# A change to a kernel

A Trainium2 kernel in raw Bass for eight cores. Each change is traced through the code before it is run; then its result is given, and at the end why.

## The inputs

From the reference program:

~~~python
D_MODEL = 2048
BATCH = 4
SEQ = 2048
DEPTH = 1
HEAD_DIM = 64
ATTN_SCALE = HEAD_DIM ** -0.5
SWA_Q_HEADS = 16
SWA_KV_HEADS = 2
SWA_WINDOW = 128
SWA_BLOCK = 128
MOBA_HEADS = 16
MOBA_BLOCK = 256
MOBA_TOPK = 3
MOBA_Q_CHUNK = 16
N_GROUPS = 4
EXPERTS_PER_GROUP = 4
N_EXPERTS = N_GROUPS * EXPERTS_PER_GROUP
D_EXPERT = 512
TOPK_IN_GROUP = 2
EPS = 1e-6
SWA_Q_DIM = SWA_Q_HEADS * HEAD_DIM
SWA_KV_DIM = SWA_KV_HEADS * HEAD_DIM
MOBA_DIM = MOBA_HEADS * HEAD_DIM
IN_COLS = SWA_Q_DIM + 2 * SWA_KV_DIM + 3 * MOBA_DIM + 2 * D_MODEL
kernel_name = "hybrid_swa_moba_hier_moe"
def setup_inputs(seed: int = 0) -> dict:
    key = jax.random.key(seed)
    ks = jax.random.split(key, 20)
    nrm = lambda k, shape, fan: jax.random.normal(k, shape, jnp.float32) * fan ** -0.5
    gain = lambda k, n: 1.0 + 0.1 * jax.random.normal(k, (n,), jnp.float32)
    return {
        "x": jax.random.normal(ks[0], (BATCH, SEQ, D_MODEL), jnp.float32),
        "g_mix": gain(ks[1], D_MODEL),
        "w_in": nrm(ks[2], (D_MODEL, IN_COLS), D_MODEL),
        "q_norm_swa": gain(ks[3], HEAD_DIM),
        "k_norm_swa": gain(ks[4], HEAD_DIM),
        "sinks": jax.random.normal(ks[5], (SWA_Q_HEADS,), jnp.float32),
        "q_norm_moba": gain(ks[6], HEAD_DIM),
        "k_norm_moba": gain(ks[7], HEAD_DIM),
        "w_up_swa": nrm(ks[8], (SWA_Q_DIM, D_MODEL), SWA_Q_DIM),
        "w_up_moba": nrm(ks[9], (MOBA_DIM, D_MODEL), MOBA_DIM),
        "w_out": nrm(ks[10], (D_MODEL, D_MODEL), D_MODEL),
        "g_ffn": gain(ks[11], D_MODEL),
        "w_router_group": nrm(ks[12], (D_MODEL, N_GROUPS), D_MODEL),
        "w_router_expert": nrm(ks[13], (N_GROUPS, D_MODEL, EXPERTS_PER_GROUP), D_MODEL),
        "w_gate_e": nrm(ks[14], (N_EXPERTS, D_MODEL, D_EXPERT), D_MODEL),
        "w_up_e": nrm(ks[15], (N_EXPERTS, D_MODEL, D_EXPERT), D_MODEL),
        "w_down_e": nrm(ks[16], (N_EXPERTS, D_EXPERT, D_MODEL), D_EXPERT),
    }
~~~

## The kernel

This version passes the check below. Parts that the changes do not touch are left out, as marked.

~~~python
import numpy as np
import ml_dtypes
from collections import Counter
from contextlib import ExitStack
import concourse.bass as bass
import concourse.mybir as mybir
from concourse.bass_utils import run_bass_kernel_spmd
F32 = mybir.dt.float32
BF16 = mybir.dt.bfloat16
U8 = mybir.dt.uint8
I32 = mybir.dt.int32
ALU = mybir.AluOpType
AF = mybir.ActivationFunctionType
AX = mybir.AxisListType
NPBF = ml_dtypes.bfloat16
D = 2048
NOWN = 1024
NKV = 2048
EPS = 1e-6
SCALE = 0.125
BIG = 32768.0
IN_COLS = 8448
# ... lines 23 to 29 stand in the diff
        self.passed = dict(passed or {})
    def wait_ge(self, sem, count):
        if count > self.passed.get(id(sem), 0):
            self.engine.wait_ge(sem, count)
            self.passed[id(sem)] = count
    def branch(self):
        return Waits(self.engine, self.passed)
def _split3(a):
    a = a.astype(np.float64)
    hi = a.astype(NPBF)
    r = a - hi.astype(np.float64)
    mid = r.astype(NPBF)
    r = r - mid.astype(np.float64)
    lo = r.astype(NPBF)
    return hi, mid, lo
def _const_tables():
    c = {}
    c["ident_bf"] = np.eye(128, dtype=np.float32).astype(NPBF)
    c["ident_f"] = np.eye(128, dtype=np.float32)
    bd = np.zeros((128, 128), np.float32)
    bd[:64, :64] = 1.0 / 64
    bd[64:, 64:] = 1.0 / 64
    c["bd64"] = bd.astype(NPBF)
    k = np.arange(128)[:, None].astype(np.float64)
    q = np.arange(128)[None, :].astype(np.float64)
    da = q - k
    da = np.where(da >= 0, da, 1e9)
    db = q + 128 - k
    db = np.where(db < 128, db, 1e9)
    c["dsw"] = np.concatenate([db, da], axis=1).astype(np.float32)
    c["mneg"] = np.where(q >= k, 0.0, -1e9).astype(NPBF)
    i = np.arange(NOWN)
    tq = (512 * (i // 256) + i % 256 - 768).astype(np.float64)
    tk = np.concatenate([tq - 256, tq])
    tabq = np.zeros((16, 6, NOWN), NPBF)
    tabk = np.zeros((16, 14, NKV), NPBF)
    ind = (np.arange(NKV)[None, :] // 256 == np.arange(8)[:, None]).astype(np.float32)
    for h in range(16):
        s = SLOPES[h]
        a = _split3(-s * tq / SCALE)
        b = _split3(s * tk / SCALE)
        for i in range(3):
            tabq[h, i] = a[i]
            tabq[h, 3 + i] = 1.0
            tabk[h, 8 + i] = 1.0
# ... lines 75 to 81 stand in the diff
def _percore_tables(hf):
    pb = np.full((128, 8, 8), -1e30, np.float32)
    for t in range(8):
        own = t // 2
        for n in range(8):
            if n == 4 + own:
                pb[:, t, n] = 1e30
            elif n < 4 and n <= own and (hf == 1 or n >= 1):
                pb[:, t, n] = 0.0
            elif 4 <= n < 4 + own:
                pb[:, t, n] = 0.0
    pv = np.full((128, 1), float(hf), np.float32)
# ... lines 94 to 98 left out
NR = 9
def attention_plan():
# ... lines 101 to 125 left out
    def load_wcols(c0):
        load = n["wload"]
        n["wload"] += 1
        put("load_w", load=load, slice=c0 // 128, jobs=slot_jobs[load % 4])
# ... lines 130 to 175 left out
    def fm_job(slot, half, lo, width, gain, outs, after=None):
        st = {}
        tiles = [1, 3, 5, 7] if half == "edge" else [(8 if half == "own" else 0) + t for t in range(lo // 128, (lo + width) // 128)]
        def step(k0):
            def fn():
                if k0 == 0:
                    st.update(new_job())
                slot_jobs[slot[0] % 4] = st["job"] + 1
                put("proj", k0=k0, job=st["job"], bank=st["bank"], free=st["free"], load=slot[0], half=half, lo=lo, width=width,
# ... lines 185 to 210 left out
    def finish_block(b, last_pv, branch, p, cols, parity, sink):
        def ln():
            put("den_ln", b=b, pv=last_pv, parity=parity, sink=sink)
        def mult():
            put("attn_out", b=b, branch=branch, p=p, cols=cols, parity=parity)
        ends.append((b, ln))
        ends.append((b, mult))
# ... lines 218 to 240 left out
    def swa_q_jobs(p):
        slot = []
        def ld():
            slot.append(load_wcols(C_QA + p * 128))
# ... lines 245 to 247 left out
        for h in range(2):
            jobs.append(fm_job(slot, "own", h * 512, 512, 0, [(("QS", p % 2, 0, h * 512), 0, 128)]))
# ... lines 250 to 279 left out
    def gate_steps(p):
        def g1():
            flush_to(pushed[0])
            put("gate", p=p, kmean=n["kmean"], hn=max(hn_of[("QA", 2 * (p % 2))], hn_of[("QA", 2 * (p % 2) + 1)]), free=bank2_free[0])
# ... lines 284 to 410 left out
    todo = [(pos, st) for pos, job in todo for st in flatten([job])]
# ... lines 412 to 458 left out
ROUTE_DGL, ROUTE_MASK, ROUTE_DSL, ROUTE_ALL = 4, 22, 26, 39
def output_plan():
# ... lines 461 to 469 left out
    def load_wo(slot):
        if wo_seq:
            cg = wo_seq.pop(0)
            n["load%d" % slot] += 1
            slot_of[cg] = slot
            put("load_wo", slot=slot, cg=cg, mm=n["mm"])
# ... lines 476 to 512 left out
    for pas, (t_lo, t_hi) in enumerate(((0, 4), (4, 6), (6, 8))):
        nb = 8 if pas == 0 else 4
        for ci in range(8):
            cg = (ci + (0, 5, 2)[pas]) % 8
            slot = slot_of[cg]
            for t in range(t_lo, t_hi):
# ... lines 519 to 521 left out
                put("wo", slot=slot, loads=n["load%d" % slot], t=t, cg=cg, bank=bank, no=no, free=free(bank))
# ... lines 523 to 528 left out
            if ci < 5:
                load_wo(slot)
# ... lines 531 to 549 left out
def routed_plan():
# ... lines 551 to 563 left out
    def gather(G):
        for k in range(16):
            b, free = pair()
            put("gather", G=G, k=k, bank=b, free=free)
            bank_free[b] = [("X_act" if k % 2 == 0 else "X_dve", 8 * G + k // 2 + 1)]
        b, free = pair()
        put("slot_w", G=G, bank=b, free=free)
        bank_free[b] = [("slot_w", G + 1)]
    def onehot_turn(G):
        b, free = pair()
        put("onehot_turn", G=G, bank=b, free=free)
        bank_free[b] = [("O_act", G + 1), ("O_dve", G + 1)]
# ... lines 576 to 583 left out
    def gateup(x):
        for fp in range(2):
            for u in range(2):
                for f in range(2):
                    i = n["slice"]
                    n["slice"] += 1
                    for lo in (0, 8):
                        put("gateup", x=x, fp=fp, u=u, f=f, lo=lo, slice=i, loaded=slice_loaded(i))
                        if combq:
                            combine(*combq.pop(0))
            put("hidden", x=x, fp=fp)
# ... lines 595 to 609 left out
    put("onehot", G=0)
# ... lines 611 to 613 left out
    for G in range(4):
        for e4 in range(4):
            x = G * 4 + e4
            gateup(x)
            assert not combq
            if e4 == 0 and G > 0:
                onehot_turn(G)
            if e4 == 2 and G < 3:
                put("onehot", G=G + 1)
            if e4 == 3 and G < 3:
                gather(G + 1)
            down(x)
    return plan, start
def build_program():
    nc = bass.Bass("TRN2", target_bir_lowering=False)
    es = ExitStack()
    def din(name, shape, dt):
        return nc.dram_tensor(name, list(shape), dt, kind="ExternalInput").ap()
    xs = din("xs", [NKV, D], F32)
    win_d = din("win", [66, 128, 2048], F32)
    wv_d = din("wv", [4, 128, 4096], F32)
    wup_d = din("wup", [16, 128, 2048], F32)
    wo_d = din("wo", [8, 128, 4096], F32)
    w_r = din("w_r", [D, 32], F32)
    wexp_d = din("wexp", [192, 128, 2048], F32)
# ... lines 639 to 645 stand in the diff
    sinks_bc = din("sinks_bc", [128, 16], F32)
    ident_bf_d = din("ident_bf", [128, 128], BF16)
    ident_f_d = din("ident_f", [128, 128], F32)
    bd64_d = din("bd64", [128, 128], BF16)
    dsw_d = din("dsw", [128, 256], F32)
    mneg_d = din("mneg", [128, 128], BF16)
    tabq_d = din("tabq", [16, 6, NOWN], BF16)
    tabk_d = din("tabk", [16, 14, NKV], BF16)
    pastbias_d = din("pastbias", [128, 64], F32)
    pvcol_d = din("pvcol", [128, 1], F32)
    y = nc.dram_tensor("y", [NOWN, D], F32, kind="ExternalOutput").ap()
    y_v = y.rearrange("(t p) d -> p t d", p=128)
    xs_own = xs[NOWN:NKV, :].rearrange("(t p) d -> p t d", p=128)
    arena = es.enter_context(nc.sbuf_tensor("arena", [128, ARENA], U8))
    psum = es.enter_context(nc.psum_tensor("psum", [128, 4096], F32))
    def PS(b, lo=0, hi=512):
        return psum[:, b * 512 + lo:b * 512 + hi]
    def PSB(b, lo=0, hi=1024):
        return psum[:, b * 512:(b + 1) * 512].bitcast(BF16)[:, lo:hi]
    class Region:
# ... lines 666 to 669 left out
        def alloc(self, shape, dt, at=None):
            nb = {F32: 4, BF16: 2, I32: 4}[dt]
            n = int(np.prod(shape[1:])) * nb
            n32 = (n + 31) // 32 * 32
            off = self.off if at is None else at
            assert off + n32 <= self.size, (off, n32, self.size)
            if at is None:
                self.off += n32
            v = arena[:, self.base + off:self.base + off + n].bitcast(dt)
            if len(shape) == 3:
                v = v.rearrange("p (a b) -> p a b", b=shape[2])
            return v
    CONST_SZ = 7680
    R1_SZ = 65536
    R2_SZ = 32768
    RC = Region(0, CONST_SZ)
    R1 = Region(CONST_SZ, R1_SZ)
    R2 = Region(CONST_SZ + R1_SZ, R2_SZ)
    R3 = Region(CONST_SZ + R1_SZ + R2_SZ, ARENA - CONST_SZ - R1_SZ - R2_SZ)
    ident_bf = RC.alloc([128, 128], BF16)
# ... lines 690 to 696 stand in the diff
    pvcol = RC.alloc([128, 1], F32)
    pastbias = RC.alloc([128, 64], F32)
    dsw = RC.alloc([128, 256], F32)
    Tsw = [RC.alloc([128, 256], F32) for _ in range(2)]
    mneg = RC.alloc([128, 128], BF16)
    ss1 = RC.alloc([128, 16], F32)
    ln1 = RC.alloc([128, 16], F32)
    rs1 = RC.alloc([128, 16], F32)
    const_loads = [(ident_bf, ident_bf_d), (ident_f, ident_f_d), (bd64, bd64_d), (gcols, gcols_d), (expsink, sinks_bc),
                   (pvcol, pvcol_d), (pastbias, pastbias_d), (dsw, dsw_d), (mneg, mneg_d), (ustrict, ustrict_d), (iota, iota_d)]
    ALL_CONST = 16 * len(const_loads)
    hTp = R1.alloc([128, 16, 1024], BF16)
# ... lines 709 to 738 left out
    xt = [R2.alloc([128, D], F32, at=i * 8192) for i in range(3)] + [R3.alloc([128, D], F32, at=off_KA + 4096)]
    gbc = R2.alloc([128, D], F32, at=3 * 8192)
    xn = [R3.alloc([128, D], BF16, at=off_KA - 8192 + i * 4096) for i in range(2)]
    junk = R3.alloc([128, D], BF16, at=off_KA)
    by_name = {"QA": QA, "KA": KA, "KS": KS, "QS": QS}
    gslot = [[R3.alloc([128, 16, 128], BF16, at=(i * 2 + j) * 4096) for j in range(2)] for i in range(2)]
    upair = [R3.alloc([128, 16, 128], BF16, at=16384 + i * 4096) for i in range(2)]
    uslot = [[upair[i][:, j * 8:j * 8 + 8, :] for j in range(2)] for i in range(2)]
    x1 = R1.alloc([128, 8, D], F32, at=0)
    R3.reset(24576)
    sga = [R3.alloc([128, 512], F32) for _ in range(2)]
    sgb = [R3.alloc([128, 512], F32) for _ in range(2)]
    tmul = [R3.alloc([128, 512], F32) for _ in range(2)]
    off_merged = R3.off
    mergedT = R3.alloc([128, 16, 1024], BF16)
    off_wo = R3.off
    woslot = [R3.alloc([128, 16, 256], BF16) for _ in range(2)]
    woslot.append(R3.alloc([128, 16, 256], BF16, at=16384))
    ring = [R3.alloc([128, 2048], BF16, at=i * 4096) for i in range(NR)]
    assert NR * 4096 <= off_merged
    R2.reset()
# ... lines 760 to 766 stand in the diff
    P = R3.alloc([128, 8, 256], BF16)
    hid = [R3.alloc([128, 4, 256], BF16) for _ in range(2)]
    off_hidend = R3.off
    R3.reset(off_wo + 2 * 8192)
    wr_sb = R3.alloc([128, 16, 32], F32)
    LT = [R3.alloc([128, 128], F32) for _ in range(2)]
    L_all = R3.alloc([128, 8, 32], F32)
    assert R3.off <= off_wo + 3 * 8192
    R3.reset(off_hidend)
    sg = [R3.alloc([128, 512], F32) for _ in range(2)]
    comb = R3.alloc([128, 8, 16], F32)
    Mb = R3.alloc([128, 8, 16], BF16)
    pos = R3.alloc([128, 8, 16], BF16)
# ... lines 780 to 788 left out
    rt_small = [R3.alloc([128, 8, 16], F32, at=off_hidend - 4096 + i * 512) for i in range(7)]
    assert R3.off <= R3.size, (R3.off, R3.size)
    gbc2 = R3.alloc([128, D], F32, at=7 * 4096)
    h2f = [h2[:, 4:6, :].rearrange("p a b -> p (a b)").bitcast(F32), R3.alloc([128, D], F32, at=0),
           R3.alloc([128, D], F32, at=off_X), R3.alloc([128, D], F32, at=off_X + 8192)]
    h2Tf = [h2[:, 6:8, :].rearrange("p a b -> p (a b)").bitcast(F32).rearrange("p (a b) -> p a b", b=128),
            R3.alloc([128, 16, 128], F32, at=8192), R3.alloc([128, 16, 128], F32, at=off_X + 16384),
            R3.alloc([128, 16, 128], F32, at=off_X + 24576)]
    h2T = R3.alloc([128, 16, 1024], BF16, at=off_X)
    hidT = R3.alloc([128, 4, 1024], BF16, at=off_Y)
# ... lines 799 to 802 left out
    sem = {}
# ... lines 804 to 814 left out
    signals("proj", "norm_square", "norm_sum", "norm_ln", "norm_exp", "norm_out", "kmean", "v_out", "sv_out")
    signals("sinks", "table", "score", "exp", "table_mult", "pv", "den_ln", "den_exp", "attn_out")
    signals("ones", "kmean_bf", "gate_mm", "gate_add", "gate_max", "sel", "sel_stage", "sel_turn", "sel_out")
    signals("gate_proj", "sigmoid", "gate_mult", "merged")
    signals("wo_mm", "x1_add", "h2_sum", "h2_ln", "h2_rs", "h2_scaled", "h2_turn", "h2T_act", "h2T_dve", "h2_bf",
            "router_mm", "router_copy", "router_turn", "logits")
    signals("route", "route_exp", "route_mm", "flag")
    signals("onehot", "gather_mm", "X_act", "X_dve", "slot_w_mm", "slot_w", "onehot_turn", "O_act", "O_dve", "slice_used", "silu", "hid",
            "Y_act", "Y_dve", "combine_mm", "y_add")
    signals("h2_all_turn", "h2_all", "dense_gate_mm", "dense_silu", "dense_hid", "dense_mm", "dense_add")
    def norm_dst(out, width):
        (name, i, row, col), lo, hi = out
        if name == "KS":
# ... lines 828 to 833 stand in the diff
            if kind == "x_turn":
                i = s["i"]
                w.wait_ge(sem["const_loaded"], ALL_CONST)
                w.wait_ge(sem["x_scaled"], i + 1)
                for k in range(16):
                    if k == 0:
                        w.wait_ge(sem["hT_lo"], i)
                    if k == 8:
                        w.wait_ge(sem["hT_hi"], i)
                    r = e.transpose(out=PSB(6 + k // 8, (k % 8) * 128, (k % 8 + 1) * 128), in_=xn[i % 2][:, k * 128:(k + 1) * 128],
                                    identity=ident_bf)
                    if k == 7:
                        r.then_inc(sem["x_turn_lo"], 1)
                r.then_inc(sem["x_turn_hi"], 1)
            elif kind == "proj":
                slot = s["load"] % 4
# ... lines 850 to 852 left out
                if s["k0"] == 0:
                    w.wait_ge(sem["w_loaded%d" % slot], 16 * (s["load"] // 4 + 1))
# ... lines 855 to 858 left out
                for k in range(s["k0"], s["k0"] + 4):
                    rhs = src[:, k] if s["half"] == "edge" else src[:, k, s["lo"]:s["lo"] + s["width"]]
                    r = e.matmul(PS(s["bank"], 0, s["width"]), lhsT=wslot[slot][:, k, :], rhs=rhs, start=(k == 0), stop=(k == 15))
# ... lines 862 to 876 left out
            elif kind == "sv_proj":
                t, slot = s["t"], s["load"] % 4
                src, tc = (hTp, t * 128) if t < 8 else (hTo, (t - 8) * 128)
                w.wait_ge(sem["w_loaded%d" % slot], 16 * (s["load"] // 4 + 1))
# ... lines 881 to 884 left out
                for k in range(16):
                    r = e.matmul(PS(s["bank"], s["j"] * 128, (s["j"] + 1) * 128), lhsT=src[:, k, tc:tc + 128], rhs=wslot[slot][:, k, :],
# ... lines 887 to 895 left out
            elif kind == "gate":
# ... lines 897 to 970 left out
    def tensor_gates(e, w):
        for it in range(32):
# ... lines 973 to 990 left out
            for bank, wt, at in ((bya, uslot[st][0], attn_swa), (byb, uslot[st][1], attn_moba)):
                for k in range(8):
                    r = e.matmul(PS(bank), lhsT=wt[:, k, :], rhs=at[:, k, tl:tl + 512], start=(k == 0), stop=(k == 7))
                r.then_inc(sem["gate_proj"], 1)
    def tensor_output(e, w):
        for s in out_plan:
            kind = s["kind"]
            if kind == "wo":
                slot, t, bank = s["slot"], s["t"], s["bank"]
                w.wait_ge(sem["wo_loaded%d" % slot], 16 * s["loads"])
# ... lines 1001 to 1004 left out
                for k in range(16):
                    r = e.matmul(PS(bank, 0, 256), lhsT=mergedT[:, k, t * 128:(t + 1) * 128], rhs=woslot[slot][:, k, :],
# ... lines 1007 to 1034 left out
        w.wait_ge(sem["route"], ROUTE_MASK)
        e.matmul(PS(0, 0, 128), lhsT=ustrict, rhs=Mb.rearrange("p t e -> p (t e)"), start=True, stop=False)
        e.matmul(PS(0, 0, 128).rearrange("p (g h e) -> p g h e", h=2, e=16)[:, :, 1, :], lhsT=onesb, rhs=Mv[:, :, 0, :],
                 start=False, stop=True)
        e.matmul(PS(1, 0, 128), lhsT=onesb, rhs=Mb.rearrange("p t e -> p (t e)"), start=True, stop=True).then_inc(sem["route_mm"], 1)
    def tensor_routed(e, w, part):
        for s in part:
            kind = s["kind"]
            if kind == "gather":
                G, k, b = s["G"], s["k"], s["bank"]
                w.wait_ge(sem["onehot"], G + 1)
                for name, count in s["free"]:
                    w.wait_ge(sem[name], count)
                if G == 0:
                    w.wait_ge(sem["h2_bf"], 8)
                for tg in range(4):
# ... lines 1051 to 1057 stand in the diff
                G, b = s["G"], s["bank"]
                w.wait_ge(sem["route"], ROUTE_ALL)
                for name, count in s["free"]:
                    w.wait_ge(sem[name], count)
                for tg in range(4):
                    for ep in range(2):
                        c0 = (tg * 2 + ep) * 6
                        for th in range(2):
                            t = tg * 2 + th
                            r = e.matmul(PS(b, c0, c0 + 6), lhsT=P[:, t, ep * 128:(ep + 1) * 128],
                                         rhs=wsp[:, t, (G * 4 + ep * 2) * 3:(G * 4 + ep * 2 + 2) * 3], start=(th == 0), stop=(th == 1))
                r.then_inc(sem["slot_w_mm"], 1)
            elif kind == "onehot_turn":
                for name, count in s["free"]:
                    w.wait_ge(sem[name], count)
                for ep in range(2):
                    for t in range(8):
                        r = e.transpose(out=PSB(s["bank"] + ep, t * 128, (t + 1) * 128), in_=P[:, t, ep * 128:(ep + 1) * 128],
                                        identity=ident_bf)
                    r.then_inc(sem["onehot_turn"], 1)
            elif kind == "gateup":
                x, fp, u, f, lo = s["x"], s["fp"], s["u"], s["f"], s["lo"]
                e4, bank, i = x % 4, s["fp"] * 2 + s["u"], s["slice"]
                if lo == 0:
                    w.wait_ge(sem[s["loaded"][0]], s["loaded"][1])
                    w.wait_ge(sem["silu"] if u == 0 else sem["hid"], 2 * (x - 1) + fp + 1)
                    w.wait_ge(sem["X_act"], 8 * (x // 4 + 1))
# ... lines 1085 to 1091 stand in the diff
            elif kind == "down":
                x, n, b, i = s["x"], s["n"], s["bank"], s["slice"]
                w.wait_ge(sem[s["loaded"][0]], s["loaded"][1])
                for name, count in s["free"]:
                    w.wait_ge(sem[name], count)
                Wv = ring[i % NR].rearrange("p (c d) -> p c d", d=512)
                for pr in range(2):
                    for fc in range(4):
                        w.wait_ge(sem["hid"], 2 * x + fc // 2 + 1)
                        r = e.matmul(PS(b + pr), lhsT=hid[x % 2][:, fc, pr * 128:(pr + 1) * 128], rhs=Wv[:, fc, :],
                                     start=(fc == 0), stop=(fc == 3))
                r.then_inc(sem["slice_used"], 1)
# ... lines 1104 to 1114 left out
    def tensor_dense(e, w):
        for t in range(8):
            for hh in range(2):
                w.wait_ge(sem["h2_all"], 2 * t + hh - 1)
                for k in range(8):
                    r = e.transpose(out=PSB(hh, k * 128, (k + 1) * 128), in_=h2[:, t, (hh * 8 + k) * 128:(hh * 8 + k + 1) * 128],
# ... lines 1121 to 1123 left out
        for x in range(16):
            for fp in range(2):
                base = x * 12 + fp * 4
                for f in range(2):
                    for n in range(2):
                        g = (x * 4 + fp * 2 + f) * 2 + n
                        for bank, i in ((n * 2, base + f), (n * 2 + 1, base + 2 + f)):
# ... lines 1131 to 1133 left out
                            Wv = ring[i % NR].rearrange("p (k f) -> p k f", f=128)
                            for k in range(16):
                                r = e.matmul(PS(bank), lhsT=Wv[:, k, :], rhs=h2T[:, k, n * 512:(n + 1) * 512], start=(k == 0), stop=(k == 15))
                            r.then_inc(sem["dense_gate_mm"], 1)
            for n in range(4):
# ... lines 1139 to 1142 left out
                Wv = ring[i % NR].rearrange("p (c d) -> p c d", d=512)
                for t in range(8):
                    m = (x * 4 + n) * 8 + t
                    w.wait_ge(sem["dense_add"], m - 3)
                    for fc in range(4):
                        r = e.matmul(PS(4 + m % 4), lhsT=hidT[:, fc, t * 128:(t + 1) * 128], rhs=Wv[:, fc, :], start=(fc == 0), stop=(fc == 3))
# ... lines 1149 to 1161 left out
    def scalar_attention(e, w):
        w.wait_ge(sem["init"], 1)
        for s in plan:
# ... lines 1165 to 1183 left out
                e.activation(out=sqb[i % 2][:, 0:width], in_=PS(s["bank"], 0, width), func=AF.Square).then_inc(sem["norm_square"], 1)
# ... lines 1185 to 1193 left out
            elif kind == "sv_out":
                w.wait_ge(sem["const_loaded"], ALL_CONST)
                w.wait_ge(sem["proj"], s["job"] + 1)
                for g in range(2):
                    for j, t in enumerate(s["tiles"]):
                        place = 3 * (t // 2) if t < 8 else 3 * ((t - 8) // 2) + 1 + t % 2
                        dst = VS[g][:, place, :].rearrange("p (a b) -> p a b", b=64)[:, 0:3:2, :]
                        src = PS(s["bank"], j * 128 + g * 64, j * 128 + g * 64 + 64).unsqueeze(1).to_broadcast([128, 2, 64])
# ... lines 1202 to 1250 left out
    def scalar_output(e, w):
        for s in out_plan:
            kind = s["kind"]
            if kind == "h2_norm":
# ... lines 1255 to 1260 left out
                e.activation(out=h2[:, t, :], in_=x1[:, t, :], func=AF.Square, accum_out=ss2[:, t:t + 1]).then_inc(sem["h2_sum"], 1)
# ... lines 1262 to 1265 left out
            elif kind == "h2_turn":
# ... lines 1267 to 1271 left out
                    e.activation(out=h2Tf[i][:, q4 * 4:(q4 + 1) * 4, :], in_=PS(bank).rearrange("p (a b) -> p a b", b=128),
                                 func=AF.Copy).then_inc(sem["h2T_act"], 1)
                if q4 == 3:
                    w.wait_ge(sem["h2_scaled"], t + 1)
                    e.activation(out=h2[:, t, :], in_=h2f[i], func=AF.Copy).then_inc(sem["h2_bf"], 1)
        w.wait_ge(sem["route"], ROUTE_DGL)
        e.activation(out=eg, in_=dgl, func=AF.Exp).then_inc(sem["route_exp"], 1)
        w.wait_ge(sem["route"], ROUTE_DSL)
        e.activation(out=ex, in_=dsl, func=AF.Exp).then_inc(sem["route_exp"], 1)
    def scalar_routed(e, w, part):
        for s in part:
            kind = s["kind"]
            if kind == "gather" and s["k"] % 2 == 0:
# ... lines 1285 to 1291 stand in the diff
                e.activation(out=O[:, 0, :], in_=PSB(s["bank"]), func=AF.Copy).then_inc(sem["O_act"], 1)
            elif kind == "hidden":
# ... lines 1294 to 1300 stand in the diff
                w.wait_ge(sem["slice_used"], s["slice"] + 1)
                w.wait_ge(sem["slot_w"], x // 4 + 1)
                w.wait_ge(sem["combine_mm"], s["combined"])
                for par in range(2):
                    r = e.activation(out=Y[ed * 64:ed * 64 + 64, par, n * 512:(n + 1) * 512], in_=PS(b)[par * 64:par * 64 + 64, :],
                                     func=AF.Copy, scale=wcur[par * 64:par * 64 + 64, e4, 0:1])
                r.then_inc(sem["Y_act"], 1)
    def scalar_dense(e, w):
        for g in range(128):
            n = g % 2
            w.wait_ge(sem["dense_gate_mm"], 2 * g + 1)
            w.wait_ge(sem["dense_hid"], g - 1)
            e.activation(out=sg[n], in_=PS(n * 2), func=AF.Silu).then_inc(sem["dense_silu"], 1)
# ... lines 1314 to 1325 left out
    def vector_attention(e, w):
        e.memset(epscol, EPS)
        e.memset(ss1, 0.0).then_inc(sem["init"], 1)
        for s in plan:
            kind = s["kind"]
            if kind == "x_norm":
# ... lines 1332 to 1335 left out
                e.scalar_tensor_tensor(out=xn[i % 2], in0=xt[sl], scalar=rs1[:, t:t + 1], op0=ALU.mult, in1=gbc,
                                       op1=ALU.mult).then_inc(sem["x_scaled"], 1)
# ... lines 1338 to 1343 left out
            elif kind == "ones":
# ... lines 1345 to 1351 left out
                for g in range(2):
                    e.tensor_scalar(out=VS[g][:, 0:1, 64:128], in0=VS[g][:, 0:1, 64:128], scalar1=pvcol[:, 0:1], scalar2=None, op0=ALU.mult)
                e.tensor_scalar(out=VA[0][:, 0:4, 64:128], in0=VA[0][:, 0:4, 64:128], scalar1=pvcol[:, 0:1], scalar2=None,
                                op0=ALU.mult).then_inc(sem["ones"], 1)
            elif kind == "ones_1":
# ... lines 1357 to 1360 left out
                e.tensor_scalar(out=VA[1][:, 0:4, 64:128], in0=VA[1][:, 0:4, 64:128], scalar1=pvcol[:, 0:1], scalar2=None, op0=ALU.mult)
            elif kind == "norm_scale":
# ... lines 1363 to 1366 left out
                for out in s["outs"]:
# ... lines 1368 to 1371 left out
                    r = e.scalar_tensor_tensor(out=dst, in0=mm, scalar=gcols[lo:hi, gain:gain + 1], op0=ALU.mult, in1=inv, op1=ALU.mult)
                r.then_inc(sem["norm_out"], 1)
                if s["kmean"] is not None:
                    buf, ci = s["kmean"]
                    w.wait_ge(sem["norm_out"], i + 1)
                    for q in range(2):
                        r = e.tensor_reduce(out=kmf[0:64, q * 8 + ci * 2:q * 8 + ci * 2 + 2],
                                            in_=KA[2 * buf + q][0:64, ci * 512:(ci + 1) * 512].rearrange("p (n l) -> p n l", l=256),
                                            axis=AX.X, op=ALU.add)
                    r.then_inc(sem["kmean"], 1)
            elif kind == "v_out":
# ... lines 1383 to 1387 left out
                if t0 == 0:
                    e.tensor_scalar(out=dst, in0=src, scalar1=pvcol[:, 0:1], scalar2=None, op0=ALU.mult).then_inc(sem["v_out"], 1)
                else:
                    e.tensor_copy(out=dst, in_=src).then_inc(sem["v_out"], 1)
            elif kind == "gate":
# ... lines 1393 to 1397 left out
                e.tensor_tensor(out=gm.rearrange("p (i a) b -> p i (a b)", i=2), in0=PS(2, 0, 128).rearrange("p (i a) -> p i a", i=2),
                                in1=pastbias.unsqueeze(1).to_broadcast([128, 2, 64]), op=ALU.add).then_inc(sem["gate_add"], 1)
# ... lines 1400 to 1404 left out
            elif kind == "sel_stage":
                p = s["p"]
                w.wait_ge(sem["gate_max"], 2 * p + 2)
                e.tensor_tensor(out=selt, in0=gm, in1=m8[:, :, 3:4].to_broadcast([128, 16, 8]), op=ALU.is_ge).then_inc(sem["sel"], 1)
                w.wait_ge(sem["sel"], p + 1)
                w.wait_ge(sem["sel_turn"], 2 * p)
                e.tensor_scalar(out=stage_t[:, :, 64:72], in0=selt, scalar1=BIG, scalar2=-BIG, op0=ALU.mult,
# ... lines 1412 to 1417 left out
            elif kind == "exp" and s["branch"] == "swa":
# ... lines 1419 to 1421 left out
                e.tensor_tensor(out=Pt[s["pi"]].rearrange("p (a b) -> p a b", b=256), in0=Sp[s["si"]].rearrange("p (a b) -> p a b", b=256),
                                in1=Tsw[h % 2].unsqueeze(1).to_broadcast([128, 2, 256]), op=ALU.mult).then_inc(sem["table_mult"], 1)
            elif kind == "attn_out":
# ... lines 1425 to 1427 left out
                w.wait_ge(sem["den_exp"], b + 1)
                e.tensor_tensor(out=dst[v0:v0 + 64, :], in0=PS(ob)[v0:v0 + 64, :], in1=Rt[r][v0:v0 + 64, :], op=ALU.mult).then_inc(sem["attn_out"], 1)
    def vector_gates(e, w):
        for it in range(32):
            c, n, alt = it // 2, it % 2, it % 2
            bya, byb = ((3, 4), (6, 7))[alt]
            w.wait_ge(sem["gate_proj"], 4 * it + 3)
            w.wait_ge(sem["sigmoid"], 2 * it + 1)
            e.tensor_tensor(out=tmul[alt], in0=PS(bya), in1=sga[alt], op=ALU.mult).then_inc(sem["gate_mult"], 1)
            w.wait_ge(sem["gate_proj"], 4 * it + 4)
            w.wait_ge(sem["sigmoid"], 2 * it + 2)
            e.tensor_tensor(out=sgb[alt], in0=PS(byb), in1=sgb[alt], op=ALU.mult).then_inc(sem["gate_mult"], 1)
# ... lines 1440 to 1445 stand in the diff
            kind = s["kind"]
            if kind == "wo":
                t, cg = s["t"], s["cg"]
                w.wait_ge(sem["wo_mm"], s["no"] + 1)
                w.wait_ge(sem["x1_loaded%d" % max(0, t - 3)], 64 if t < 4 else 16)
                e.tensor_tensor(out=x1[:, t, cg * 256:(cg + 1) * 256], in0=PS(s["bank"], 0, 256), in1=x1[:, t, cg * 256:(cg + 1) * 256],
                                op=ALU.add).then_inc(sem["x1_add"], 1)
            elif kind == "h2_norm":
                t, i = s["t"], s["buf"]
                w.wait_ge(sem["gbc2_loaded"], 16)
                w.wait_ge(sem["x1_add"], s["adds"])
                w.wait_ge(sem["h2_rs"], t + 1)
                for name, count in s["h2f_free"]:
                    w.wait_ge(sem[name], count)
                e.scalar_tensor_tensor(out=h2f[i], in0=x1[:, t, :], scalar=rs2[:, t:t + 1], op0=ALU.mult, in1=gbc2,
                                       op1=ALU.mult).then_inc(sem["h2_scaled"], 1)
# ... lines 1462 to 1467 left out
                              in_=PS(s["bank"]).rearrange("p (a b) -> p a b", b=128)).then_inc(sem["h2T_dve"], 1)
# ... lines 1469 to 1472 left out
                e.tensor_copy(out=LT[t % 2][0:32, :], in_=PS(s["bank"], 0, 128)[0:32, :]).then_inc(sem["router_copy"], 1)
# ... lines 1474 to 1476 left out
                e.tensor_copy(out=L_all[:, t, :], in_=PS(s["bank"], 0, 32)).then_inc(sem["logits"], 1)
# ... lines 1478 to 1487 left out
    def vector_route_head(e, w):
        done = [0]
        def then(r):
            done[0] += 1
            r.then_inc(sem["route"], 1)
            w.wait_ge(sem["route"], done[0])
        def first_of(mask):
            then(e.tensor_tensor(out=wt, in0=mask, in1=desc, op=ALU.mult))
            then(e.tensor_reduce(out=tie, in_=wt, axis=AX.X, op=ALU.max))
            then(e.tensor_tensor(out=mask, in0=wt, in1=tie.to_broadcast([128, 8, 4]), op=ALU.is_equal))
# ... lines 1498 to 1501 left out
        then(e.tensor_reduce(out=mg, in_=lg, axis=AX.X, op=ALU.max))
        then(e.tensor_tensor(out=ohg, in0=lg, in1=mg.to_broadcast([128, 8, 4]), op=ALU.is_ge))
        then(e.tensor_tensor(out=dgl, in0=lg, in1=mg.to_broadcast([128, 8, 4]), op=ALU.subtract))
        assert done[0] == ROUTE_DGL
        first_of(ohg)
        then(e.tensor_tensor(out=tmp16.rearrange("p t (g e) -> p t g e", e=4), in0=le.rearrange("p t (g e) -> p t g e", e=4),
                             in1=ohg.unsqueeze(3).to_broadcast([128, 8, 4, 4]), op=ALU.mult))
        then(e.tensor_reduce(out=sl, in_=tmp16.rearrange("p t (g e) -> p t e g", e=4), axis=AX.X, op=ALU.add))
        then(e.tensor_reduce(out=l1, in_=sl, axis=AX.X, op=ALU.max))
        then(e.tensor_tensor(out=msk, in0=sl, in1=l1.to_broadcast([128, 8, 4]), op=ALU.is_ge))
        first_of(msk)
        then(e.scalar_tensor_tensor(out=sl2, in0=msk, scalar=-1e30, op0=ALU.mult, in1=sl, op1=ALU.add))
        then(e.tensor_reduce(out=l2, in_=sl2, axis=AX.X, op=ALU.max))
        then(e.tensor_tensor(out=msk2, in0=sl2, in1=l2.to_broadcast([128, 8, 4]), op=ALU.is_ge))
        first_of(msk2)
        then(e.tensor_tensor(out=msk, in0=msk, in1=msk2, op=ALU.add))
        then(e.tensor_tensor(out=Mb.rearrange("p t (g e) -> p t g e", e=4), in0=ohg.unsqueeze(3).to_broadcast([128, 8, 4, 4]),
                             in1=msk.unsqueeze(2).to_broadcast([128, 8, 4, 4]), op=ALU.mult))
        assert done[0] == ROUTE_MASK, done[0]
        w.wait_ge(sem["route_mm"], 1)
        then(e.tensor_reduce(out=flag_f.rearrange("p (g e) -> p g e", e=16), in_=PS(1, 0, 128).rearrange("p (g h e) -> p g e h", h=2, e=16),
                             axis=AX.X, op=ALU.add))
        then(e.tensor_reduce(out=flag_m, in_=flag_f, axis=AX.X, op=ALU.max))
        e.tensor_scalar(out=flag_i, in0=flag_m, scalar1=CAP + 0.5, scalar2=None, op0=ALU.is_gt).then_inc(sem["flag"], 1)
        then(e.scalar_tensor_tensor(out=pos.rearrange("p t e -> p (t e)"), in0=PS(0, 0, 128), scalar=1.0, op0=ALU.add,
                                    in1=Mb.rearrange("p t e -> p (t e)"), op1=ALU.mult))
        return done
    def vector_route_tail(e, w, done):
        def then(r):
            done[0] += 1
            r.then_inc(sem["route"], 1)
            w.wait_ge(sem["route"], done[0])
        then(e.tensor_tensor(out=dsl, in0=sl, in1=l1.to_broadcast([128, 8, 4]), op=ALU.subtract))
        assert done[0] == ROUTE_DSL, done[0]
        w.wait_ge(sem["route_exp"], 1)
        then(e.tensor_reduce(out=sumg, in_=eg, axis=AX.X, op=ALU.add))
        then(e.reciprocal(out=gp, in_=sumg))
        w.wait_ge(sem["route_exp"], 2)
        then(e.tensor_tensor(out=exm, in0=ex, in1=msk, op=ALU.mult))
        then(e.tensor_reduce(out=den, in_=exm, axis=AX.X, op=ALU.add))
        then(e.reciprocal(out=fac, in_=den))
        then(e.tensor_tensor(out=fac, in0=fac, in1=gp, op=ALU.mult))
        then(e.tensor_tensor(out=wexp, in0=exm, in1=fac.to_broadcast([128, 8, 4]), op=ALU.mult))
        then(e.tensor_tensor(out=comb.rearrange("p t (g e) -> p t g e", e=4), in0=ohg.unsqueeze(3).to_broadcast([128, 8, 4, 4]),
                             in1=wexp.unsqueeze(2).to_broadcast([128, 8, 4, 4]), op=ALU.mult))
        then(e.tensor_copy(out=wv3[:, :, :, 0], in_=comb))
        then(e.tensor_tensor(out=r1, in0=comb, in1=wv3[:, :, :, 0], op=ALU.subtract))
        then(e.tensor_copy(out=wv3[:, :, :, 1], in_=r1))
        then(e.tensor_tensor(out=r2, in0=r1, in1=wv3[:, :, :, 1], op=ALU.subtract))
        then(e.tensor_copy(out=wv3[:, :, :, 2], in_=r2))
        assert done[0] == ROUTE_ALL, done[0]
    def vector_routed(e, w, part, done=None):
        for s in part:
            kind = s["kind"]
# ... lines 1556 to 1571 stand in the diff
                w.wait_ge(sem["slot_w_mm"], G + 1)
                w.wait_ge(sem["Y_act"], 16 * (G - 1))
                for par in range(2):
                    for ed in range(2):
                        for pr in range(2):
                            r = e.tensor_reduce(out=wsl[G % 2].rearrange("p (c d) a -> p a d c", d=2)[par * 64:(par + 1) * 64, pr, ed, :],
                                                in_=pv[ed * 64:(ed + 1) * 64, pr, par, :, ed, :], axis=AX.X, op=ALU.add)
                r.then_inc(sem["slot_w"], 1)
            elif kind == "onehot_turn":
                w.wait_ge(sem["onehot_turn"], 2 * s["G"] + 2)
                e.tensor_copy(out=O[:, 1, :], in_=PSB(s["bank"] + 1)).then_inc(sem["O_dve"], 1)
            elif kind == "hidden":
# ... lines 1584 to 1591 stand in the diff
                w.wait_ge(sem["slice_used"], s["slice"] + 1)
                w.wait_ge(sem["slot_w"], x // 4 + 1)
                w.wait_ge(sem["combine_mm"], s["combined"])
                for par in range(2):
                    r = e.tensor_scalar(out=Y[ed * 64:ed * 64 + 64, 2 + par, n * 512:(n + 1) * 512], in0=PS(b + 1)[par * 64:par * 64 + 64, :],
                                        scalar1=wcur[par * 64:par * 64 + 64, e4, 1:2], scalar2=None, op0=ALU.mult)
                r.then_inc(sem["Y_dve"], 1)
            elif kind == "combine":
                n, tg, b = s["n"], s["tg"], s["bank"]
                w.wait_ge(sem["combine_mm"], s["no"] + 1)
                w.wait_ge(sem["x1_add"], 64)
                w.wait_ge(sem["y_add"], s["before"])
                e.tensor_tensor(out=x1[:, tg * 2:tg * 2 + 2, n * 512:(n + 1) * 512],
                                in0=psum[:, b * 512:(b + 2) * 512].rearrange("p (a c) -> p a c", c=512),
                                in1=x1[:, tg * 2:tg * 2 + 2, n * 512:(n + 1) * 512], op=ALU.add).then_inc(sem["y_add"], 1)
    def vector_dense(e, w):
# ... lines 1608 to 1613 left out
        for x in range(16):
            w.wait_ge(sem["dense_mm"], 32 * x)
            for gi in range(8):
# ... lines 1617 to 1619 left out
                e.tensor_tensor(out=hidT[:, gi // 2, n * 512:(n + 1) * 512], in0=PS(n * 2 + 1), in1=sg[n], op=ALU.mult).then_inc(sem["dense_hid"], 1)
            for n in range(4):
                for t in range(8):
# ... lines 1623 to 1625 left out
                    e.scalar_tensor_tensor(out=x1[:, t, n * 512:(n + 1) * 512], in0=PS(4 + m % 4), scalar=comb[:, t, x:x + 1], op0=ALU.mult,
# ... lines 1627 to 1713 left out
    def sync(e):
# ... lines 1715 to 1742 left out
        for s in out_plan:
            kind = s["kind"]
            if kind == "load_wo":
                slot, cg = s["slot"], s["cg"]
                w.wait_ge(sem["wo_converted%d" % (cg // 4)], 64)
                if slot == 2:
                    w.wait_ge(sem["gate_proj"], 128)
                w.wait_ge(sem["wo_mm"], s["mm"])
                e.dma_start(out=woslot[slot].rearrange("p a b -> p (a b)"), in_=wobf_d[cg]).then_inc(sem["wo_loaded%d" % slot], 16)
# ... lines 1752 to 1791 left out
def _col_slices(w, n):
    return np.ascontiguousarray(w.reshape(16, 128, -1, n).transpose(2, 1, 0, 3).reshape(-1, 128, 16 * n))
def _expert_slices(wg, wu, wd):
# ... lines 1795 to 1797 left out
    w = np.concatenate([g[:, 0:2], u[:, 0:2], g[:, 2:4], u[:, 2:4], d], axis=1)
    return np.ascontiguousarray(w.reshape(192, 128, 2048))
def _prepare_inputs(inputs, cores):
# ... lines 1801 to 1804 left out
    f = lambda a: np.ascontiguousarray(np.asarray(a, dtype=np.float32))
    x = f(inputs["x"])
    shared = {
        "win": _col_slices(f(inputs["w_in"]), 128), "wv": _col_slices(f(inputs["w_in"])[:, C_VB:C_VB + 1024], 256),
        "wup": _col_slices(np.concatenate([f(inputs["w_up_swa"]), f(inputs["w_up_moba"])], axis=0), 128),
        "wo": _col_slices(f(inputs["w_out"]), 256),
        "w_r": np.ascontiguousarray(np.concatenate(
            [f(inputs["w_router_group"]), f(inputs["w_router_expert"]).transpose(1, 0, 2).reshape(D, 16),
             np.zeros((D, 12), np.float32)], axis=1)),
        "wexp": _expert_slices(f(inputs["w_gate_e"]), f(inputs["w_up_e"]), f(inputs["w_down_e"])),
        "ustrict": c["ustrict"], "iota": c["iota"],
        "gmix_bc": np.ascontiguousarray(np.broadcast_to(f(inputs["g_mix"])[None, :], (128, D))),
        "gffn_bc": np.ascontiguousarray(np.broadcast_to(f(inputs["g_ffn"])[None, :], (128, D))),
        "gcols": np.ascontiguousarray(np.stack(
            [np.tile(f(inputs[k]), 2) for k in ("q_norm_swa", "k_norm_swa", "q_norm_moba", "k_norm_moba")], axis=1)),
        "sinks_bc": np.ascontiguousarray(np.broadcast_to(f(inputs["sinks"])[None, :], (128, 16))),
# ... lines 1821 to 1824 left out
    for cid in cores:
# ... lines 1826 to 1829 left out
        m["xs"] = np.ascontiguousarray(xs_)
# ... lines 1831 to 1834 left out
def kernel(**inputs):
# ... lines 1836 to 1841 left out
    out = np.empty((4, 2048, D), np.float32)
# ... lines 1843 to 1846 left out
~~~

## The check

Each version is built for the chip and then run in the instruction-level simulator with its race detector on. The run must end, and the outputs must be finite and agree with the reference within bounds. A version can fail by a data race, a semaphore race, a deadlock, NaN or inf, wrong values, a read of memory that it has not written, or a refusal by the build. The simulator fills memory that was never written with NaN and refuses most reads of bytes that still belong to an earlier tile. The race detector takes semaphore waits and drains, with what follows from them, as order. Queue order serves between TensorE's matmuls and transposes, except in the row-tile case below; on another engine it does not order a compute instruction's write after an earlier compute instruction's read, whatever the distance. It also counts as data races, when nothing orders them, two engines on one PSUM bank and 32-partition quadrant, reads included; two matmuls from different row tiles of one tiling mode into one bank and quadrant; and two Pool instructions in which different Q7 cores both read or both write the same 16 partitions, the cores being counted from each operand's start partition. A wait on an engine's compute instruction covers its earlier compute instructions. Most reads of SBUF or PSUM bytes last written under another tensor's name are refused, padding included.

## Change 1, to the kernel above

~~~diff
--- before.py
+++ after.py
@@ -23,7 +23,7 @@
 C_QA, C_KA, C_VA, C_QB, C_KB, C_VB, C_GA, C_GB = 0, 1024, 1152, 1280, 2304, 3328, 4352, 6400
 SLOPES = [2.0 ** (-(h + 1) / 2.0) for h in range(16)]
 ARENA = 211968
-CAP = 64
+SLOTS, CAP = 64, 56
 class Waits:
     def __init__(self, engine, passed=None):
         self.engine = engine
@@ -75,7 +75,8 @@
             tabk[h, 11 + i] = b[i]
         tabk[h, 0:8] = ind.astype(NPBF)
     c["ustrict"] = np.triu(np.ones((128, 128), np.float32), 1).astype(NPBF)
-    c["iota"] = np.broadcast_to(np.arange(1, CAP + 1, dtype=np.float32), (128, CAP)).astype(NPBF)
+    slot = np.arange(1, SLOTS + 1, dtype=np.float32)
+    c["iota"] = np.broadcast_to(np.where(slot <= CAP, slot, -1.0), (128, SLOTS)).astype(NPBF)
     c["tabq"] = tabq
     c["tabk"] = tabk
     return c
@@ -639,7 +640,7 @@
     wbf_d = nc.dram_tensor("wbf", [NCONV, 128, 2048], BF16).ap()
     wobf_d = nc.dram_tensor("wobf", [8, 128, 4096], BF16).ap()
     ustrict_d = din("ustrict", [128, 128], BF16)
-    iota_d = din("iota", [128, CAP], BF16)
+    iota_d = din("iota", [128, SLOTS], BF16)
     gmix_bc = din("gmix_bc", [128, D], F32)
     gffn_bc = din("gffn_bc", [128, D], F32)
     gcols_d = din("gcols", [128, 4], F32)
@@ -690,7 +691,7 @@
     ident_f = RC.alloc([128, 128], F32)
     bd64 = RC.alloc([128, 128], BF16)
     ustrict = RC.alloc([128, 128], BF16)
-    iota = RC.alloc([128, CAP], BF16)
+    iota = RC.alloc([128, SLOTS], BF16)
     gcols = RC.alloc([128, 4], F32)
     epscol = RC.alloc([128, 1], F32)
     expsink = RC.alloc([128, 16], F32)
@@ -760,7 +761,7 @@
     h2 = R2.alloc([128, 8, D], BF16)
     off_X = off_merged
     off_Y = off_X + 32768
-    X = R3.alloc([128, 16, 1024], BF16, at=off_X)
+    X = R3.alloc([128, 16, 16 * CAP], BF16, at=off_X)
     R3.reset(off_Y)
     Y = R3.alloc([128, 4, D], BF16)
     O = R3.alloc([128, 2, 1024], BF16)
@@ -828,6 +829,10 @@
             dst = KS[i][row:row + hi - lo, :].rearrange("p (c x) -> p c x", x=384)
             return dst[:, :, 0:128] if col < 0 else dst[:, col:col + 2, 128:384]
         return by_name[name][i][row:row + hi - lo, col:col + width]
+    def gathered(b):
+        return psum[:, b * 512:(b + 2) * 512].rearrange("p (t c) -> p t c", c=256)[:, :, 0:4 * CAP].rearrange("p t (e s) -> p e t s", s=CAP)
+    def live(v):
+        return v.rearrange("p (f c) -> p f c", c=256)[:, :, 0:4 * CAP]
     def tensor_attention(e, w):
         for s in plan:
             kind = s["kind"]
@@ -1051,7 +1056,8 @@
                     bank, c0 = b + tg // 2, (tg % 2) * 256
                     for th in range(2):
                         t = tg * 2 + th
-                        r = e.matmul(PS(bank, c0, c0 + 256), lhsT=h2[:, t, k * 128:(k + 1) * 128], rhs=P[:, t, :],
+                        r = e.matmul(PS(bank, c0, c0 + 4 * CAP), lhsT=h2[:, t, k * 128:(k + 1) * 128],
+                                     rhs=P[:, t, :].rearrange("p (e s) -> p e s", s=SLOTS)[:, :, 0:CAP],
                                      start=(th == 0), stop=(th == 1))
                 r.then_inc(sem["gather_mm"], 1)
             elif kind == "slot_w":
@@ -1085,7 +1091,7 @@
                     w.wait_ge(sem["X_dve"], 8 * (x // 4 + 1))
                 Wv = ring[i % NR].rearrange("p (k f) -> p k f", f=128)
                 for k in range(lo, lo + 8):
-                    r = e.matmul(PS(bank, f * 256, f * 256 + 256), lhsT=Wv[:, k, :], rhs=X[:, k, e4 * 256:(e4 + 1) * 256],
+                    r = e.matmul(PS(bank, f * 256, f * 256 + 4 * CAP), lhsT=Wv[:, k, :], rhs=X[:, k, e4 * 4 * CAP:(e4 + 1) * 4 * CAP],
                                  start=(k == 0), stop=(k == 15))
                 if lo == 8:
                     r.then_inc(sem["slice_used"], 1)
@@ -1285,7 +1291,7 @@
                 k, b = s["k"], s["bank"]
                 w.wait_ge(sem["gather_mm"], 16 * s["G"] + k + 1)
                 e.activation(out=X[:, k, :].rearrange("p (e t s) -> p e t s", e=4, s=CAP),
-                             in_=psum[:, b * 512:(b + 2) * 512].rearrange("p (t e s) -> p e t s", e=4, s=CAP),
+                             in_=gathered(b),
                              func=AF.Copy).then_inc(sem["X_act"], 1)
             elif kind == "onehot_turn":
                 w.wait_ge(sem["onehot_turn"], 2 * s["G"] + 1)
@@ -1294,7 +1300,7 @@
                 x, fp = s["x"], s["fp"]
                 w.wait_ge(sem["slice_used"], 12 * x + 4 * fp + 2)
                 w.wait_ge(sem["hid"], 2 * (x - 1) + fp + 1)
-                e.activation(out=sg[fp], in_=PS(fp * 2), func=AF.Silu).then_inc(sem["silu"], 1)
+                e.activation(out=live(sg[fp]), in_=live(PS(fp * 2)), func=AF.Silu).then_inc(sem["silu"], 1)
             elif kind == "down":
                 x, n, b = s["x"], s["n"], s["bank"]
                 e4, ed, wcur = x % 4, x % 2, wsl[(x // 4) % 2]
@@ -1440,6 +1446,8 @@
             w.wait_ge(sem["gate_mult"], 2 * it + 2)
             e.tensor_tensor(out=mergedT[:, c, n * 512:(n + 1) * 512], in0=tmul[alt], in1=sgb[alt], op=ALU.add).then_inc(sem["merged"], 1)
     def vector_output(e, w):
+        for h in hid:
+            e.memset(h.rearrange("p f (t s) -> p f t s", s=SLOTS)[:, :, :, CAP:SLOTS], 0.0)
         e.memset(ss2, 0.0)
         e.memset(onesb, 1.0).then_inc(sem["init"], 1)
         for s in out_plan:
@@ -1556,16 +1564,16 @@
             if kind == "onehot":
                 G = s["G"]
                 w.wait_ge(sem["onehot_turn"], 2 * G)
-                e.tensor_tensor(out=P.rearrange("p t (e s) -> p t e s", s=CAP),
-                                in0=pos[:, :, G * 4:G * 4 + 4].unsqueeze(3).to_broadcast([128, 8, 4, CAP]),
-                                in1=iota.unsqueeze(1).unsqueeze(1).to_broadcast([128, 8, 4, CAP]), op=ALU.is_equal).then_inc(sem["onehot"], 1)
+                e.tensor_tensor(out=P.rearrange("p t (e s) -> p t e s", s=SLOTS),
+                                in0=pos[:, :, G * 4:G * 4 + 4].unsqueeze(3).to_broadcast([128, 8, 4, SLOTS]),
+                                in1=iota.unsqueeze(1).unsqueeze(1).to_broadcast([128, 8, 4, SLOTS]), op=ALU.is_equal).then_inc(sem["onehot"], 1)
                 if G == 0:
                     vector_route_tail(e, w, done)
             elif kind == "gather" and s["k"] % 2 == 1:
                 k, b = s["k"], s["bank"]
                 w.wait_ge(sem["gather_mm"], 16 * s["G"] + k + 1)
                 e.tensor_copy(out=X[:, k, :].rearrange("p (e t s) -> p e t s", e=4, s=CAP),
-                              in_=psum[:, b * 512:(b + 2) * 512].rearrange("p (t e s) -> p e t s", e=4, s=CAP)).then_inc(sem["X_dve"], 1)
+                              in_=gathered(b)).then_inc(sem["X_dve"], 1)
             elif kind == "slot_w":
                 G = s["G"]
                 pv = PS(s["bank"], 0, 48).rearrange("p (a q c d j) -> p a q c d j", a=2, q=2, c=2, d=2)
@@ -1584,8 +1592,11 @@
                 x, fp = s["x"], s["fp"]
                 w.wait_ge(sem["slice_used"], 12 * x + 4 * fp + 4)
                 w.wait_ge(sem["silu"], 2 * x + fp + 1)
-                e.tensor_tensor(out=hid[x % 2][:, fp * 2:fp * 2 + 2, :].rearrange("p a b -> p (a b)"), in0=PS(fp * 2 + 1), in1=sg[fp],
-                                op=ALU.mult).then_inc(sem["hid"], 1)
+                for f in range(2):
+                    up, gate = PS(fp * 2 + 1, f * 256, f * 256 + 4 * CAP), sg[fp][:, f * 256:f * 256 + 4 * CAP]
+                    r = e.tensor_tensor(out=hid[x % 2][:, fp * 2 + f, :].rearrange("p (t s) -> p t s", s=SLOTS)[:, :, 0:CAP],
+                                        in0=up.rearrange("p (t s) -> p t s", s=CAP), in1=gate.rearrange("p (t s) -> p t s", s=CAP), op=ALU.mult)
+                r.then_inc(sem["hid"], 1)
             elif kind == "down":
                 x, n, b = s["x"], s["n"], s["bank"]
                 e4, ed, wcur = x % 4, x % 2, wsl[(x // 4) % 2]
~~~

### Trace

1. The diff in order.
- `SLOTS, CAP = 64, 56` separates slot pitch from capacity.
- `iota`: 64 wide, entries 57 to 64 become -1. Its `din` and `RC.alloc` keep 64 columns.
- `X`: [128, 16, 896] bf16 at `off_X`, formerly 1024 wide.
- `gathered(b)` and `live(v)`: views of the first 224 columns of each 256.
- Gather matmul: 224 columns out, rhs takes 56 of each 64 columns of `P`.
- `gateup`: 224 columns at `f * 256`, rhs `X` at `e4 * 224`.
- Scalar gather copy, vector gather copy and Silu: use the new views.
- `vector_output`: new memsets of `hid` pad columns, slots 56 to 63 of each 64.
- `onehot`: pitch 64 under the name `SLOTS`.
- `hidden` on vector: two multiplies into the first 56 of each 64 columns of `hid`, one increment.

2. One-hot. `pos` is `(PS(0) + 1) * Mb`, so 0 for an unchosen token and at least 1 for a chosen one. `iota` is 1 to 56, then -1. No `pos` equals -1, so `P[:, t, e*64+56 : e*64+64]` is 0. A `pos` of 57 matches nothing, but `flag_i` tests `CAP + 0.5` = 56.5 against the count, so that case raises the flag. The expected load is 256 tokens times 2 of 16 experts, about 32 with deviation near 5; 56 leaves the routed path as the likely one. Closed.

3. Gather geometry. For tg = 0: bank b, columns 0 to 223; tg = 1: bank b, 256 to 479; tg = 2: bank b+1, 0 to 223; tg = 3: b+1, 256 to 479. The rhs is [128, 4, 56], which is 224 elements, equal to the output. `gathered(b)` gives (e, t, s) = (4, 4, 56) with t stepping 256 and s inside 224: only written PSUM is read. The destination `X[:, k, :]` splits 896 as e=4, t=4, s=56. Shapes agree. Partitions come from dim 0 in every view. Two groups share a bank, but each runs start to stop before the next starts, as before. Closed by `[:, :, 0:4 * CAP]`.

4. Gate and up. For e4 = 0 the rhs is `X[:, k, 0:224]`, for e4 = 1 224:448, for e4 = 3 672:896, the end of the row. The output for f = 1 is columns 256 to 479. `live(PS(fp * 2))` is [128, 2, 224] and matches `live(sg[fp])`, so no unwritten PSUM column enters Silu. Within the bank the f=0 group ends at k=15 (lo=8) before f=1 begins; a cleared written-bit does not clear data, as the Trainium skill's PSUM page says. Closed.

5. The two `hidden` multiplies. f = 0 reads PSUM columns 0 to 223 and `sg` 0 to 223; f = 1 reads 256 to 479. Destinations are [128, 4, 56] in `hid[x % 2][:, fp*2+f, :]` at pitch 64. Is the first multiply covered when only the second increments? A wait on an engine's compute instruction covers its earlier compute instructions, so `w.wait_ge(sem["hid"], 2 * x + fc // 2 + 1)` covers both. The count stays one per fp. One PSUM input each, legal for VectorE. Closed.

6. The pad of `hid`. `down` takes `lhsT=hid[x % 2][:, fc, pr * 128:(pr + 1) * 128]`, all 128 columns, slots 56 to 63 included. Through the `hid` views those bytes are written only by the new memset, since `hidden` writes `0:CAP`. Who touches the bytes between the memset and the first `down`?

Offsets in R3: `R3.reset(24576)` and six [128, 512] F32 tiles of 2048 bytes give `off_merged` = 36864. `mergedT` is 32768 bytes, so `off_wo` = 69632. `off_Y` = `off_X + 32768` = 69632. `Y` takes 16384 (to 86016), `O` 4096 (to 90112), `P` 4096 (to 94208), each `hid` 2048: `hid[0]` is 94208 to 96256, `hid[1]` 96256 to 98304, and `off_hidend` = 98304.

`rt_small` is placed `at=off_hidend - 4096 + i * 512` for i = 0 to 6, that is 94208 to 97792. The scratch of the router lies on all of `hid[0]` and on 1536 of the 2048 bytes of `hid[1]`.

7. Timing. The memset stands at the top of `vector_output`. `vector_route_head` and `vector_route_tail` come later, since they need the logits, and the tail runs inside the first `onehot`. Before the change this overlay was harmless, because `hidden` wrote every column of `hid` after routing. Now the pad keeps whatever routing left. No second memset appears in the hunks.

8. Which scratch bytes meet the pad? A slot group is 128 bytes, its pad bytes 112 to 127. In a [128, 8, 16] F32 tile a t row is 64 bytes, so the pad is entries 12 to 15 of each odd t. Every `rt_small` tile has such places: i = 0 to 3 in `hid[0]`, 4 to 6 in `hid[1]`. The lines that hand these tiles to names are left out, so which value sits in which place is not shown. The printed routing uses three tensors 16 wide (`tmp16`, `r1`, `r2`) and about a dozen of 4 wide, which fits seven such tiles.

9. Does stale scratch matter? `slot_w` is formed from `P`, whose pad columns are 0, so the weight of a pad slot is 0. `Y` in a pad row is the product times 0, and `O` is 0 there. Any finite garbage thus vanishes, even the high half of -1e30. That would rescue the values.

A non-finite does not vanish. Each F32 word is read as two bf16 numbers; the low one is the low 16 bits of the float. Its exponent field is all ones for about 1 word in 256 with a full mantissa. `r1` has its low 8 bits clear and is safe. `tmp16` holds router logits for chosen groups: 128 partitions, 4 odd t, 4 entries, about a quarter non-zero, near 512 words and about 2 such patterns per core. Full 4-wide values such as `sl`, `dgl`, `ex` or `exm` would add more if they lie in the pad, which is not shown. One NaN or inf in `hid` spoils a product over fc, then NaN times 0 or inf times 0 is NaN in `Y`, and the combine matmul multiplies it by 0 from `O`, again NaN, into every token of that tile.

10. Other ways to fail first. Race on the memset: the gates loop already waited for `gate_proj` 128 and `sigmoid` 64, so TensorE and ScalarE are past their earlier use of these bytes. Its order against routing writes runs through later semaphores (`init`, `h2_rs` and the waits around them). A refused read by name: `rt_small` and `hid` are both views of `arena`, and every byte has been written. Space shrinks or stays. The memset view is [128, 4, 4, 8] bf16 in SBUF, legal on VectorE.

11. Weighing. The index changes agree. The fault is the pad memset placed before routing scratch overlays it. The likely outcome is NaN in `Y` and the output on the routed path; finite leftovers would be multiplied by 0, so wrong finite values are unlikely, and a pass needs every low half in the pad to miss the all-ones exponent. Forecast: NaN.

Verdict before the run: it produces NaN or inf (chance of passing: 12 in 100).

### Result

The version produced NaN or inf.

~~~text
NonfiniteError: arena has 2 nan elements, 0.01220703125%
~~~

## Trying a fix

Steps 6 to 9 found this. The message's 2 elements at 0.01220703125% imply a 16384-element arena read, matching one 128 by 128 `lhsT` slice of `hid` in `down`. Zero the pad after routing scratch; `hidden` rewrote exactly those bytes originally, so its old ordering applies.

~~~diff
--- before.py
+++ after.py
@@ -1447,6 +1447,4 @@
             e.tensor_tensor(out=mergedT[:, c, n * 512:(n + 1) * 512], in0=tmul[alt], in1=sgb[alt], op=ALU.add).then_inc(sem["merged"], 1)
     def vector_output(e, w):
-        for h in hid:
-            e.memset(h.rearrange("p f (t s) -> p f t s", s=SLOTS)[:, :, :, CAP:SLOTS], 0.0)
         e.memset(ss2, 0.0)
         e.memset(onesb, 1.0).then_inc(sem["init"], 1)
@@ -1593,4 +1591,6 @@
                 w.wait_ge(sem["slice_used"], 12 * x + 4 * fp + 4)
                 w.wait_ge(sem["silu"], 2 * x + fp + 1)
+                if x < 2:
+                    e.memset(hid[x % 2][:, fp * 2:fp * 2 + 2, :].rearrange("p f (t s) -> p f t s", s=SLOTS)[:, :, :, CAP:SLOTS], 0.0)
                 for f in range(2):
                     up, gate = PS(fp * 2 + 1, f * 256, f * 256 + 4 * CAP), sg[fp][:, f * 256:f * 256 + 4 * CAP]
~~~

For x of 0 and 1, both fp values clear their pad columns after the router is done and before the increment of `hid` that `down` awaits. Later multiplies touch only live columns, so the zeros persist. The memset adds no count and no space, and is disjoint from the multiplies. Left-out overlays or a hidden fault in the new views remain possible, but the printed geometry agrees, so a pass is likely. Chance of passing: 88 in 100.

The patched version passed the check.

The pass confirms that clearing the pad within `hidden`, for x of 0 and 1, is late enough and in order before `down`. The size of the read alone would also fit a [128, 8, 16] scratch tile, but the patch leaves the router's reads as they were, and of the printed reads only `down` takes the pad columns of `hid`. The pass does not show which scratch tile held the NaN, and the patched version was not run on a chip. The patch cures the fault and gives up no part of the change. The printed code shows no other fault of the change.

## Why change 1 failed

A clear must follow every write through another view of the same bytes that comes before the read. Here the router's scratch in `rt_small` lies over `hid` and was written between the clear and the first `down`; before the change `hidden` wrote all 256 columns after routing, which protected it.

A chip would probably hold the same leftovers (inferred, not run): if a NaN times the zero slot weight stays NaN there, outputs would be spoiled wherever such a pattern occurs.

The trace in hindsight. Steps 6 and 7 decided it, with the byte overlap and the misplaced memset; step 9 gave the reason for NaN rather than wrong values. The offsets 36864, 69632, 94208 and 98304, the pad entries 12 to 15 of odd t, and the estimate of 512 words and about 2 patterns all recount.

The result settles the doubt of step 11 as to whether a bad pattern lands in the pad; the tile-to-name assignment of step 8 rests on left-out lines and stays open. Step 10's order through `init` and `h2_rs` was partly a guess; the patched version no longer needs it, since its memset stands in `hidden`. Step 11 was right about NaN but placed it too late, in `Y` and the output: the run stopped at the earlier read of `hid` in `down`. A NaN that had passed through that product would have filled a row of 512 columns, where the message counts 2 elements of 16384.

To carry over. When a change stops a full overwrite of a buffer and relies on a one-time clear of the rest, list every view that shares those bytes and put the clear after the last write through any of them that comes before the first read of the cleared part, and ordered before that read. A later zero weight removes finite leftovers, not NaN.
